# A change to a kernel

A Trainium2 kernel in Tile for eight cores. Each change is traced through the code before it is run; then its result is given, and at the end why.

## The inputs

From the reference program:

~~~python
D_MODEL = 1024
BATCH = 1
SEQ = 256
DEPTH = 2
N_META = 16
HEAD_DIM = 64
N_Q_HEADS = 8
N_KV_HEADS = 2
GROUP = N_Q_HEADS // N_KV_HEADS
ATTN_WIDTH = N_Q_HEADS * HEAD_DIM
KV_WIDTH = N_KV_HEADS * HEAD_DIM
WINDOW = 128
BLOCK = 128
CONV_CH = D_MODEL // 2
CONV_WIDTH = 31
N_BUCKETS = 32
MAX_DISTANCE = 128
D_FF = 2816
N_EXPERTS = 8
TOP_K = 2
D_EXPERT = 1408
N_DENSE = (DEPTH + 1) // 2
N_MOE = DEPTH // 2
ALPHA = (2 * DEPTH) ** 0.25
BETA = (8 * DEPTH) ** -0.25
LN_EPS = 1e-5
Q_END = ATTN_WIDTH
K_END = Q_END + KV_WIDTH
V_END = K_END + KV_WIDTH
GLU_END = V_END + 2 * CONV_CH
GA_END = GLU_END + D_MODEL
GC_END = GA_END + D_MODEL
IN_WIDTH = GC_END
kernel_name = "hybrid_swa_conformer_moe_deepnorm"
_drawn_inputs = setup_float32
def setup_float32(seed: int = 0) -> dict:
    key = jax.random.key(0)
    ks = iter(jax.random.split(key, 32))
    n = lambda shape, s: jax.random.normal(next(ks), shape, jnp.float32) * s
    D = D_MODEL
    return {
        "x": n((BATCH, SEQ, D), 1.0),
        "meta_tokens": n((N_META, D), 1.0),
        "emb_ln_g": 1.0 + n((D,), 0.02),
        "emb_ln_b": n((D,), 0.02),
        "rel_bias": n((N_BUCKETS, N_Q_HEADS), 0.5),
        "w_in": n((DEPTH, D, IN_WIDTH), D ** -0.5),
        "conv_dw": n((DEPTH, CONV_WIDTH, CONV_CH), CONV_WIDTH ** -0.5),
        "conv_b": n((DEPTH, CONV_CH), 0.02),
        "conv_ln_g": 1.0 + n((DEPTH, CONV_CH), 0.02),
        "conv_ln_b": n((DEPTH, CONV_CH), 0.02),
        "sinks": n((DEPTH, N_Q_HEADS), 0.5),
        "w_attn_proj": n((DEPTH, ATTN_WIDTH, D), ATTN_WIDTH ** -0.5),
        "w_conv_proj": n((DEPTH, CONV_CH, D), CONV_CH ** -0.5),
        "w_out": n((DEPTH, D, D), BETA * D ** -0.5),
        "ln1_g": 1.0 + n((DEPTH, D), 0.02),
        "ln1_b": n((DEPTH, D), 0.02),
        "ffn_w_gate": n((N_DENSE, D, D_FF), D ** -0.5),
        "ffn_w_up": n((N_DENSE, D, D_FF), D ** -0.5),
        "ffn_w_down": n((N_DENSE, D_FF, D), BETA * D_FF ** -0.5),
        "router": n((N_MOE, D, N_EXPERTS), D ** -0.5),
        "moe_w_gate": n((N_MOE, N_EXPERTS, D, D_EXPERT), D ** -0.5),
        "moe_w_up": n((N_MOE, N_EXPERTS, D, D_EXPERT), D ** -0.5),
        "moe_w_down": n((N_MOE, N_EXPERTS, D_EXPERT, D), BETA * D_EXPERT ** -0.5),
        "ln2_g": 1.0 + n((DEPTH, D), 0.02),
        "ln2_b": n((DEPTH, D), 0.02),
    }
def setup_float32(seed=0):
    import zlib
    import numpy as np
    out = dict(_drawn_inputs(seed))
    spreads = {}
    factors = {'conv_b': 4.655, 'conv_ln_g': 14.124, 'conv_ln_b': 14.635, 'sinks': 8.0, 'rel_bias': 2.727}
    for name, (base, spread) in spreads.items():
        noise = np.random.default_rng([zlib.crc32(name.encode()), seed]).standard_normal(out[name].shape)
        drawn = base * np.exp(spread * noise) if base else spread * noise
        out[name] = __import__('jax').numpy.asarray(drawn.astype(out[name].dtype))
    for name, factor in factors.items():
        out[name] = (out[name] * factor).astype(out[name].dtype)
    return out
def setup_inputs():
    return {k: jnp.asarray(v).astype(jnp.bfloat16) for k, v in setup_float32(0).items()}
~~~

## The kernel

This version passes the check below.

~~~python
import math
import ml_dtypes
import numpy as np
import concourse.bass as bass
from concourse import mybir
BF = mybir.dt.bfloat16
F32 = mybir.dt.float32
I32 = mybir.dt.int32
AF = mybir.ActivationFunctionType
OP = mybir.AluOpType
AX = mybir.AxisListType
G8 = [list(range(8))]
ALPHA = float((2 * 2) ** 0.25)
EPS = 1e-5
MASK = -30000.0
ORDER = "212101110101120221111010100100010101110001011110000010110001011100000011001000110100100010010111110100100111101000111011000110001000101010011001011011101111"
ALL = ("core_a", "core_b", "hbm")
def input_shard_spec():
    return {
        "rel_bias": (None, ALL),
        "conv_dw": (None, None, ALL),
        "conv_b": (None, ALL),
        "conv_ln_g": (None, ALL),
        "conv_ln_b": (None, ALL),
        "sinks": (None, ALL),
        "w_attn_proj": (None, None, ALL),
        "w_conv_proj": (None, None, ALL),
        "w_out": (None, ALL, None),
        "ffn_w_gate": (None, None, ALL),
        "ffn_w_up": (None, None, ALL),
        "ffn_w_down": (None, ALL, None),
        "moe_w_gate": (None, ALL, None, None),
        "moe_w_up": (None, ALL, None, None),
        "moe_w_down": (None, ALL, None, None),
    }
def _bucket(d):
    n = np.maximum(d, 0)
    nf = np.maximum(n, 1).astype(np.float32)
    large = 16 + (np.log(nf / np.float32(16)) / np.float32(np.log(128 / 16)) * 16).astype(np.int32)
    return np.where(n < 16, n, np.minimum(large, 31))
def _onehot():
    j = np.arange(256)
    jm = np.arange(144)
    dists = [127 - j, 255 - j, 143 - jm, 271 - jm]
    banded = [True, True, False, False]
    cols = []
    for d, banded_ in zip(dists, banded):
        m = np.zeros((33, len(d)), np.float32)
        b = _bucket(d)
        bad = ((d < 0) | (d >= 128)) if banded_ else np.zeros(len(d), bool)
        for i in range(len(d)):
            m[32 if bad[i] else b[i], i] = 1.0
        cols.append(m)
    return np.concatenate(cols, 1)
def kernel(tc, ins, outs):
    nc = tc.nc
    from contextlib import ExitStack
    with ExitStack() as es:
        cp = es.enter_context(tc.tile_pool(name="const", bufs=1))
        wp = es.enter_context(tc.tile_pool(name="wts", bufs=1))
        sp = es.enter_context(tc.tile_pool(name="work", bufs=1))
        gp = es.enter_context(tc.tile_pool(name="gath", bufs=1))
        pp = es.enter_context(tc.tile_pool(name="ps", bufs=4, space=bass.MemoryType.PSUM))
        dp = es.enter_context(tc.tile_pool(name="dram", bufs=1, space=bass.MemoryType.DRAM))
        _Kernel(nc, tc, ins, outs, cp, wp, sp, gp, pp, dp).run()
class _Kernel:
    def __init__(self, nc, tc, ins, outs, cp, wp, sp, gp, pp, dp):
        self.nc, self.tc, self.ins, self.outs = nc, tc, ins, outs
        self.cp, self.wp, self.sp, self.gp, self.pp, self.dp = cp, wp, sp, gp, pp, dp
        self.ncoll = 0
    def mm_ps(self, g):
        return self.pp.tile([128, 512], F32, tag=f"mm{g}", bufs=2, name="mm")
    def st_ps(self, g):
        return self.pp.tile([128, 512], F32, tag=f"st{g}", bufs=1, name="st")
    def tp_ps(self, g, n):
        return self.pp.tile([128, n], BF, tag=f"tp{g}", bufs=1, name="tp")
    def wk(self, g, shape, dt, name, tag=None):
        return self.sp.tile(shape, dt, name=name, tag=(tag or name) + str(g))
    def rsqrt(self, out, x, a, e, p=slice(0, 128)):
        nc = self.nc
        nc.scalar.activation(out, x.bitcast(I32), AF.Exp, scale=self.seed_scale, bias=self.seedb[p])
        nc.vector.tensor_tensor(a, out, out, OP.mult)
        nc.vector.tensor_tensor(e, a, x, OP.mult)
        nc.vector.tensor_scalar(a, e, 0.375, -1.25, OP.mult, OP.add)
        nc.vector.tensor_tensor(a, a, e, OP.mult)
        nc.vector.scalar_tensor_tensor(out, a, 1.875, out, OP.add, OP.mult)
    def sig2(self, out, t, x):
        self.nc.vector.scalar_tensor_tensor(out, t, 1.0, x, OP.add, OP.mult)
    def coll(self, src, dst, inc_kw, feed=0):
        tc = self.tc
        self.ncoll += 1
        with tc.collective(
            replica_groups=G8, shared_outs=[dst], sems=1, stream=f"x{self.ncoll}"
        ) as cc:
            (r,) = cc.sems
            inc = cc.remote_dma_broadcast_einops(dst, src, remote_sem=r, **inc_kw)
            trig = cc.last_trigger
            cc.wait_inc(r, inc, acquire=[dst])
        while self.lazy and feed > 0:
            size, fn = self.lazy.pop(0)
            feed -= size
            d = fn()
            tc.add_manual_dep(
                d.ins, trig.ins.name,
                mybir.DependencyInfo(mybir.DependencyClass.Sync, mybir.DependencyReason.DATA),
                reason="weights behind the exchange",
            )
    def allgather(self, src, dims, dt, name, tag, feed):
        e = self.gp.tile([128, 8] + dims, dt, name=name, tag=tag)
        self.coll(src, e[:].rearrange("p r a b -> p r (a b)") if len(dims) == 2 else e[:],
                  dict(repeat="R p f -> S p R f"), feed)
        return e
    def interleave(self, gens):
        free = {}
        step = 0
        live = [[t, i, gen, None] for i, (t, gen) in enumerate(gens)]
        while live:
            ready = [e for e in live if e[1] == int(ORDER[step])] if step < len(ORDER) else [e for e in live if e[3] is None or e[3] in self.flags]
            e = min(ready, key=lambda e: (max(e[0], self.flags.get(e[3], 0.0)) + 1.5 * (e[1] == 1), e[1]))
            step += 1
            now = max(e[0], self.flags.get(e[3], 0.0))
            e[3] = None
            self.now = now
            try:
                spec = next(e[2])
            except StopIteration:
                live.remove(e)
                continue
            for eng, cost in spec:
                if eng == "W":
                    e[3] = cost
                elif eng == "F":
                    self.flags[cost] = now
                elif eng == "L":
                    now += cost
                else:
                    now = max(now, free.get(eng, 0.0)) + cost
                    free[eng] = now
                    now += 0.15
            e[0] = now
    def load_consts(self):
        nc, ins, cp, sp = self.nc, self.ins, self.cp, self.sp
        bf = ml_dtypes.bfloat16
        eye = np.eye(128, dtype=np.float32)
        i64 = np.concatenate([np.eye(64), np.eye(64)], 0).astype(np.float32)
        packed = np.concatenate([eye[::-1], i64], 1).astype(bf)
        idc = nc.inline_tensor(eye.astype(bf), name="id_const")
        pk = nc.inline_tensor(np.ascontiguousarray(packed), name="pk_const")
        oh = nc.inline_tensor(np.ascontiguousarray(_onehot().astype(bf)), name="oh_const")
        xa = sp.tile([128, 1024], BF, name="xa", tag="gt0")
        xm = sp.tile([16, 1024], BF, name="xm", tag="part0")
        xb = sp.tile([128, 1024], BF, name="xb", tag="gt1")
        self.xs = [xa, xm, xb]
        idt = cp.tile([128, 128], BF, name="idt")
        nc.scalar.preload_act_table_set("exp_and_others")
        rb = cp.tile([33, 1], BF, name="rb")
        nc.vector.memset(rb[:], MASK)
        ohs = sp.tile([33, 800], BF, name="ohs", tag="mact1")
        ve = cp.tile([16, 128], BF, name="ve")
        put = nc.sync.dma_start
        put(out=xa[:], in_=ins["x"][0, 0:128])
        put(out=xm[:], in_=ins["meta_tokens"][:, :])
        put(out=idt[:], in_=idc[:, :])
        put(out=rb[0:32, :], in_=ins["rel_bias"][:, :])
        put(out=ohs[:], in_=oh[:, :])
        put(out=ve[0:8, :], in_=ins["emb_ln_g"].rearrange("(k p) -> k p", p=128))
        put(out=ve[8:16, :], in_=ins["emb_ln_b"].rearrange("(k p) -> k p", p=128))
        put(out=xb[:], in_=ins["x"][0, 128:256])
        self.ident = idt[:]
        self.ve = ve
        small = nc.gpsimd.dma_start
        self.seed_scale = -0.5 * math.log(2.0) / 2**23
        self.seedb = cp.tile([128, 1], F32, name="seedb")
        nc.vector.memset(self.seedb[:], 0.5 * math.log(2.0) * (127 - 0.043))
        self.ones = cp.tile([128, 128], BF, name="ones")
        nc.vector.memset(self.ones[:], 1.0)
        self.avg = cp.tile([128, 128], BF, name="avg")
        nc.vector.memset(self.avg[:], 1.0 / 1024)
        self.cavg = cp.tile([128, 1], BF, name="cavg")
        nc.vector.memset(self.cavg[:], 1.0 / 512)
        self.pk = cp.tile([128, 192], BF, name="pk")
        small(out=self.pk[:], in_=pk[:, :])
        self.rev = self.pk[:, 0:128]
        self.i64 = self.pk[:, 128:192]
        dws = []
        for l in range(2):
            d = cp.tile([16, 128], BF, name=f"dwr{l}")
            nc.vector.memset(d[:], 0.0)
            dws.append(d)
        def dwload(l):
            small(out=dws[l][0:15, :], in_=ins["conv_dw"][l, 0:30].rearrange("(a b) c -> a (b c)", b=2))
            small(out=dws[l][15:16, 0:64], in_=ins["conv_dw"][l, 30:31])
        dwload(0)
        self.vt = cp.tile([96, 128], BF, name="vt")
        nc.vector.memset(self.vt[:], 0.0)
        self.snk = cp.tile([1, 2], BF, name="snk")
        def vecload():
            small(out=self.snk[:], in_=ins["sinks"].rearrange("a b -> b a"))
            row = 64
            for nm in ("conv_b", "conv_ln_g", "conv_ln_b"):
                small(out=self.vt[row:row + 2, 64:128], in_=ins[nm][:, :])
                row += 2
            row = 0
            for nm in ("ln1_g", "ln1_b", "ln2_g", "ln2_b"):
                small(out=self.vt[row:row + 16, :], in_=ins[nm].rearrange("l (k p) -> (l k) p", p=128))
                row += 16
            dwload(1)
        self.vecload = vecload
        self.consts2 = (dws, ohs, rb)
    def bias_consts(self):
        nc, cp, sp = self.nc, self.cp, self.sp
        dws, ohs, rb = self.consts2
        gv = cp.tile([1, 800], BF, name="gv")
        for o, n in ((0, 512), (512, 288)):
            ps = self.st_ps(1)
            nc.tensor.matmul(ps[0:1, 0:n], lhsT=rb[:], rhs=ohs[:, o:o + n], start=True, stop=True)
            nc.scalar.copy(gv[:, o:o + n], ps[0:1, 0:n])
        gd = self.dp.tile([1, 800], BF, name="gd")
        nc.scalar.dma_start(out=gd[:], in_=gv[:])
        self.gd = gd
        self.vecload()
    def hank_load(self):
        gd = self.gd
        self.hank = self.cp.tile([128, 288], BF, name="hank")
        for so, n, st, do in ((0, 128, 256, 0), (512, 16, 144, 256)):
            base = gd[0:1, so:so + n]
            src = bass.AP(tensor=base.tensor, offset=base.offset, ap=[[1, 128], [st, 2], [1, n]])
            self.nc.scalar.dma_start(out=self.hank[:, do:do + 2 * n].rearrange("p (a b) -> p a b", a=2), in_=src)
    def bias_mats(self):
        nc, cp = self.nc, self.cp
        ps = self.st_ps(1)
        nc.tensor.matmul(ps[:, 0:288], lhsT=self.rev, rhs=self.hank[:], start=True, stop=True)
        self.bm = [cp.tile([128, 144], BF, name="bm0"), cp.tile([128, 272], BF, name="bm1")]
        nc.scalar.copy(self.bm[0][:, 0:16], ps[:, 256:272])
        nc.scalar.copy(self.bm[0][:, 16:144], ps[:, 0:128])
        nc.scalar.copy(self.bm[1][:, 0:16], ps[:, 272:288])
        nc.scalar.copy(self.bm[1][:, 16:144], ps[:, 128:256])
        nc.scalar.copy(self.bm[1][:, 144:272], ps[:, 0:128])
    def vec_consts(self):
        nc, cp = self.nc, self.cp
        ps = self.tp_ps(1, 96)
        nc.tensor.transpose(ps[:, 0:96], self.vt[:], self.ident[0:96, 0:96])
        self.vec = cp.tile([128, 96], F32, name="vec")
        nc.vector.tensor_copy(self.vec[:], ps[:, 0:96])
        self.cvh = cp.tile([128, 4], F32, name="cvh")
        nc.vector.tensor_scalar(self.cvh[:], self.vec[:, 66:70], 0.5, None, OP.mult)
        self.avec = cp.tile([128, 64], F32, name="avec")
        nc.vector.tensor_scalar(self.avec[:], self.vec[:, 0:64], ALPHA, None, OP.mult)
    def conv_consts(self, l):
        nc, cp = self.nc, self.cp
        dws, _, _ = self.consts2
        ps = self.tp_ps(1, 16)
        nc.tensor.transpose(ps[:, 0:16], dws[l][:], self.ident[0:16, 0:16])
        col = cp.tile([128, 16], F32, name=f"dwc{l}")
        nc.vector.tensor_scalar(col[:], ps[:, 0:16], 0.5, None, OP.mult)
        dg = cp.tile([128, 16, 64], BF, name=f"diag{l}")
        nc.gpsimd.tensor_tensor(
            dg[:],
            self.i64.unsqueeze(1).broadcast_to([128, 16, 64]),
            col[:].unsqueeze(2).broadcast_to([128, 16, 64]),
            OP.mult,
        )
        self.diag.append(dg)
    def load_weights(self):
        nc, tc, ins, wp = self.nc, self.tc, self.ins, self.wp
        pid = nc.sync.partition_id()
        kv = pid // 4
        self.win, self.wac, self.wo = [], [], []
        dma = nc.sync.dma_start
        self.lazy = []
        def later(size, out, in_):
            self.lazy.append((size, lambda: dma(out=out, in_=in_)))
        chain = []
        def now(size, out, in_):
            d = dma(out=out, in_=in_)
            if len(chain) >= 4:
                tc.add_manual_dep(
                    d.ins, chain[-4].ins.name,
                    mybir.DependencyInfo(mybir.DependencyClass.Sync, mybir.DependencyReason.DATA),
                    reason="short weight queue",
                )
            chain.append(d)
        def win(l, put):
            t = wp.tile([128, 8, 576], BF, name=f"win{l}")
            src = ins["w_in"][l].rearrange("(k p) f -> p k f", p=128)
            o = 0
            for st, n in ((pid * 64 + 768, 64), (pid * 64 + 1280, 64), (kv * 64 + 512, 64), (kv * 64 + 640, 64),
                          (pid * 64, 64), (pid * 128 + 1792, 128), (pid * 128 + 2816, 128)):
                put(n * 2 / 128 * 0.73, t[:, :, o:o + n], src[:, :, bass.ds(st, n)])
                o += n
            self.win.append(t)
        def proj(l, put):
            t = wp.tile([128, 8, 128], BF, name=f"wac{l}")
            put(0.73, t[0:64], ins["w_attn_proj"][l].rearrange("(r d) f -> d r f", d=64))
            put(0.73, t[64:128], ins["w_conv_proj"][l].rearrange("(r d) f -> d r f", d=64))
            self.wac.append(t)
            t = wp.tile([128, 1, 1024], BF, name=f"wo{l}")
            put(0.75, t[:, 0], ins["w_out"][l])
            self.wo.append(t)
        win(0, now)
        proj(0, now)
        self.fg = wp.tile([128, 8, 384], BF, name="fg")
        self.fu = wp.tile([128, 8, 384], BF, name="fu")
        self.fd = wp.tile([128, 3, 1024], BF, name="fd")
        for t, nm in ((self.fg, "ffn_w_gate"), (self.fu, "ffn_w_up")):
            nc.vector.memset(t[:, :, 352:384], 0.0)
            src = ins[nm][0].rearrange("(k p) f -> p k f", p=128)
            for k in (0, 4):
                now(1.09, t[:, k:k + 4, 0:352], src[:, k:k + 4])
        nc.vector.memset(self.fd[96:128, 2, :], 0.0)
        now(1.59, self.fd[:, 0:2, :], ins["ffn_w_down"][0, 0:256].rearrange("(k p) f -> p k f", p=128))
        now(0.6, self.fd[0:96, 2, :], ins["ffn_w_down"][0, 256:352])
        win(1, now)
        proj(1, later)
        self.rt = wp.tile([128, 8, 8], BF, name="rt")
        now(0.1, self.rt[:], ins["router"][0].rearrange("(k p) e -> p k e", p=128))
        self.mg = wp.tile([128, 8, 1408], BF, name="mg")
        self.mu = wp.tile([128, 8, 1408], BF, name="mu")
        self.md = wp.tile([128, 11, 1024], BF, name="md")
        for k in range(8):
            for t, nm in ((self.mg, "moe_w_gate"), (self.mu, "moe_w_up")):
                src = ins[nm][0, 0].rearrange("(k p) f -> p k f", p=128)
                later(1.09, t[:, k:k + 1], src[:, k:k + 1])
        src = ins["moe_w_down"][0, 0].rearrange("(k p) f -> p k f", p=128)
        for k in range(11):
            later(0.8, self.md[:, k:k + 1], src[:, k:k + 1])
    def startup(self):
        nc, gp, cp = self.nc, self.gp, self.cp
        xa, xm, xb = self.xs
        vps = self.tp_ps(1, 96)
        nc.tensor.transpose(vps[:, 0:16], self.ve[:], self.ident[0:16, 0:16])
        vec = self.vece = cp.tile([128, 16], F32, name="vece")
        for g, T in ((0, 144), (1, 128)):
            self.h[g] = gp.tile([128, 8, T], BF, name=f"hin{g}", tag=f"eQ{g}")
        mv = cp.tile([128, 2, 3], F32, name="mv")
        rs = cp.tile([128, 4, 3], F32, name="ers")
        nc.vector.memset(mv[:], 1.0)
        junk = self.wk(1, [128, 1024], BF, "junk", tag="part")
        bs = self.wk(0, [128, 2, 6], F32, "bs")
        def act_stats(x, n, i):
            nc.scalar.activation(junk[0:n], x[0:n], AF.Copy, scale=1.0 / 1024, accum_out=mv[0:n, 0, i:i + 1])
            nc.scalar.activation(junk[0:n], x[0:n], AF.Square, scale=1.0 / 32, accum_out=rs[0:n, 3, i:i + 1])
        def var(n, i):
            nc.vector.tensor_tensor(rs[0:n, 2, i:i + 1], mv[0:n, 0, i:i + 1], mv[0:n, 0, i:i + 1], OP.mult)
            nc.vector.tensor_tensor(mv[0:n, 1, i:i + 1], rs[0:n, 3, i:i + 1], rs[0:n, 2, i:i + 1], OP.subtract)
        def norm(x, n, i):
            nc.vector.tensor_scalar(x[0:n, :], x[0:n, :], mv[0:n, 0, i:i + 1], rs[0:n, 1, i:i + 1], OP.subtract, OP.mult)
        def tp4(x, n, k, ps):
            for j in range(4):
                nc.tensor.transpose(ps[:, j * n:j * n + n], x[0:n, (k + j) * 128:(k + j + 1) * 128], self.ident[0:n, 0:n])
        def evac(g, c0, kk, ps, act):
            o = self.h[g][:, kk, c0:c0 + 128]
            src = ps[:, (kk % 4) * 128:(kk % 4) * 128 + 128]
            if act:
                nc.scalar.activation(o, src, AF.Identity, bias=vec[:, 8 + kk:9 + kk], scale=vec[:, kk:kk + 1])
            else:
                nc.vector.tensor_scalar(o, src, vec[:, kk:kk + 1], vec[:, 8 + kk:9 + kk], OP.mult, OP.add)
        mmt = lambda g: self.pp.tile([128, 512], BF, tag=f"mm{g}", bufs=2, name="mmt")
        act_stats(xm, 16, 1)
        for j in range(2):
            nc.vector.bn_stats(bs[:, j, :], xa[:, j * 512:(j + 1) * 512])
        nc.vector.bn_aggr(mv[:, :, 0], bs[:])
        var(16, 1)
        nc.vector.tensor_scalar(rs[:, 0, 0:2], mv[:, 1, 0:2], EPS, None, OP.add)
        self.rsqrt(rs[:, 1, 0:2], rs[:, 0, 0:2], rs[:, 2, 0:2], rs[:, 3, 0:2])
        act_stats(xb, 128, 2)
        norm(xa, 128, 0)
        norm(xm, 16, 1)
        nc.vector.tensor_copy(vec[:], vps[:, 0:16])
        self.conv_consts(0)
        pa = [self.tp_ps(0, 512), mmt(0)]
        for i in range(2):
            tp4(xa, 128, 4 * i, pa[i])
        pm = mmt(0)
        for k in range(8):
            nc.tensor.transpose(pm[:, k * 16:k * 16 + 16], xm[0:16, k * 128:(k + 1) * 128], self.ident[0:16, 0:16])
        var(128, 2)
        for k in (1, 3, 5, 7):
            evac(0, 16, k, pa[k // 4], True)
        for k in (0, 2, 4, 6):
            evac(0, 16, k, pa[k // 4], False)
        hm = self.wk(0, [128, 8, 16], F32, "hm", tag="z")
        c = lambda i: vec[:, i:i + 8].unsqueeze(2).broadcast_to([128, 8, 16])
        nc.vector.tensor_tensor(hm[:], pm[:, 0:128].rearrange("p (k n) -> p k n", n=16), c(0), OP.mult)
        nc.vector.tensor_tensor(self.h[0][:, :, 0:16], hm[:], c(8), OP.add)
        nc.vector.tensor_scalar(rs[:, 0, 2:3], mv[:, 1, 2:3], EPS, None, OP.add)
        self.rsqrt(rs[:, 1, 2:3], rs[:, 0, 2:3], rs[:, 2, 2:3], rs[:, 3, 2:3])
        norm(xb, 128, 2)
        self.bias_consts()
        def finish_b():
            pb = [self.tp_ps(1, 512), mmt(1)]
            for i in range(2):
                tp4(xb, 128, 4 * i, pb[i])
                yield (("P", 0.5),)
            for k in range(8):
                evac(1, 0, k, pb[k // 4], k % 2 == 1)
                if k % 2:
                    yield (("D", 0.25),)
        self.finish_b = finish_b
    def own_embed(self, g):
        m = 18 if g == 0 else 16
        hs = self.gp.tile([128, 8, m], F32, name=f"hs0{g}", tag=f"hs{g}", bufs=2)
        for d0, w, base in (((2, 16, 16), (0, 2, 0)) if g == 0 else ((0, 16, 0),)):
            self.nc.vector.tensor_scalar(hs[:, :, d0:d0 + w], self.h[g][:, :, bass.ds(self.pidv * w + base, w)], ALPHA,
                                         None, OP.mult)
        self.hs[g] = hs
    def hk(self, l, g, k, real=False):
        h = self.h[g]
        if l == 0:
            return h[:, k, :]
        return h[:, :, k, 2:18] if (real and g == 0) else h[:, :, k, :]
    def own_ln(self, g, ps, scale, hs, n, gi, bi, name, last=False):
        nc, gp = self.nc, self.gp
        z = self.wk(g, [128, 8, n], F32, f"z{n}", tag="z")
        zb = self.wk(g, [128, 2, 8, n], BF, f"zb{n}", tag="zb2")
        nc.vector.scalar_tensor_tensor(z[:], ps.rearrange("p (k n) -> p k n", n=n), scale, hs, OP.mult, OP.add)
        nc.scalar.activation(zb[:, 1], z[:], AF.Square)
        nc.vector.tensor_copy(zb[:, 0], z[:])
        st = self.st_ps(g)
        sv = st[:, 0:2 * n].rearrange("p (a n) -> p a n", a=2)
        for k in range(8):
            nc.tensor.matmul(sv, lhsT=self.avg[:], rhs=zb[:, :, k, :], start=k == 0, stop=k == 7)
        yield (("D", 0.2), ("A", 0.2), ("P", 0.2))
        q = self.wk(g, [128, 6, n], F32, f"lq{n}", tag="lq")
        m, m2, x, r, a, e = (q[:, i] for i in range(6))
        b = lambda v: v.unsqueeze(1).broadcast_to([128, 8, n])
        c = lambda v, i: v[:, i:i + 8].unsqueeze(2).broadcast_to([128, 8, n])
        nc.vector.tensor_copy(m, sv[:, 0])
        nc.vector.tensor_tensor(m2, m, m, OP.mult)
        nc.vector.scalar_tensor_tensor(x, sv[:, 1], EPS, m2, OP.add, OP.subtract)
        nc.vector.tensor_tensor(z[:], z[:], b(m), OP.subtract)
        nc.scalar.activation(r, x.bitcast(I32), AF.Exp, scale=self.seed_scale, bias=self.seedb[:])
        nc.vector.tensor_tensor(a, r, r, OP.mult)
        nc.vector.tensor_tensor(e, a, x, OP.mult)
        nc.vector.tensor_scalar(a, e, 0.375, -1.25, OP.mult, OP.add)
        nc.vector.tensor_tensor(a, a, e, OP.mult)
        nc.vector.tensor_tensor(z[:], z[:], c(self.vec, gi), OP.mult)
        nc.vector.scalar_tensor_tensor(r, a, 1.875, r, OP.add, OP.mult)
        nc.vector.tensor_tensor(z[:], z[:], b(r), OP.mult)
        hb = self.wk(g, [128, 8, n], BF, f"hb{n}", tag="hb")
        nc.vector.tensor_tensor(hb[:], z[:], c(self.vec, bi), OP.add)
        yield (("D", 0.6), ("A", 0.2), ("D", 1.5))
        self.ln_out = hb, z, (name, n, bi)
    def keep_h(self, g):
        _, z, (name, n, bi) = self.ln_res[g]
        hn = self.gp.tile([128, 8, n], F32, name=name, tag=f"hs{g}", bufs=2)
        self.nc.vector.scalar_tensor_tensor(
            hn[:], z[:], ALPHA, self.avec[:, bi:bi + 8].unsqueeze(2).broadcast_to([128, 8, n]), OP.mult, OP.add
        )
        self.hs[g] = hn
    def mixer(self, l, g):
        nc, sp, gp = self.nc, self.sp, self.gp
        S = self.S[l]
        W = self.win[l]
        T = 144 if g == 0 else 128
        t0 = 0 if g == 0 else 144
        off = 16 if (l == 1 and g == 0) else 0
        Tq = T - off
        mixed = l == 1 and g == 0
        inter = l == 0 and g == 0
        rj = lambda ap, j: ap.rearrange("p (r j) -> p r j", j=j)
        def nat(dst, d0, src):
            if not mixed:
                return [(dst[:, d0:d0 + T], src)]
            s = rj(src, 18)
            return [(rj(dst[:, d0 + 16:d0 + 144], 16), s[:, :, 2:18]), (rj(dst[:, d0:d0 + 16], 2), s[:, :, 0:2])]
        def proj(ps, c0, n, real=False):
            t = ps if l == 0 else rj(ps, 18 if (mixed and not real) else 16)
            for k in range(8):
                nc.tensor.matmul(t, lhsT=W[:, k, c0:c0 + n], rhs=self.hk(l, g, k, real), start=k == 0, stop=k == 7)
        pv, pk = self.mm_ps(g), self.mm_ps(g)
        proj(pv[:, 0:T], 0, 128)
        yield (("P", 1.0),)
        proj(pk[:, 0:T], 128, 128)
        th = self.wk(g, [64, 144], F32, "th")
        nc.scalar.activation(th[:, 0:T], pv[64:128, 0:T], AF.Tanh, scale=0.5)
        X, kv, V = S["X"], S["kv"], S["V"]
        for (d, s), (_, t) in zip(nat(X[0:64], 30 + t0, pv[0:64, 0:T]), nat(X[0:64], 30 + t0, th[:, 0:T])):
            self.sig2(d, t, s)
        nc.scalar.copy(X[64:128, 29 + t0:29 + t0 + T], X[0:64, 30 + t0:30 + t0 + T])
        yield (("P", 1.0), ("F", f"x{l}{g}"), ("W", f"x{l}0"))
        for d, s in nat(kv, t0, pk[:, 0:T]):
            nc.vector.tensor_copy(d, s)
        hi = slice(64, 128)
        c0 = t0 + off
        ps = self.mm_ps(g)
        for i in range(15):
            nc.tensor.matmul(ps[64:128, 0:Tq], lhsT=self.diag[l][:, i, :], rhs=X[:, 2 * i + c0:2 * i + c0 + Tq],
                             start=i == 0, stop=False)
        nc.tensor.matmul(ps[64:128, 0:Tq], lhsT=self.diag[l][0:64, 15, :], rhs=X[0:64, 30 + c0:30 + c0 + Tq],
                         start=False, stop=True)
        yield (("P", 1.9),)
        zc = self.wk(g, [128, 144], F32, "zc")
        cb = self.vec[hi, 64 + l:65 + l]
        zb = self.wk(g, [128, 2, 144], BF, "zb")
        nc.vector.tensor_scalar(zb[hi, 0, 0:Tq], ps[hi, 0:Tq], cb, None, OP.add)
        nc.scalar.activation(zb[hi, 1, 0:Tq], ps[hi, 0:Tq], AF.Square, bias=cb)
        nc.vector.tensor_scalar(zc[hi, 0:Tq], ps[hi, 0:Tq], cb, None, OP.add)
        pq = self.mm_ps(g)
        proj(pq[0:64, 0:Tq], 256, 64, True)
        yield (("P", 1.0),)
        ns = 2 if inter else 1
        st = self.st_ps(g)
        for a in range(2):
            nc.tensor.matmul(st[:, a * ns:a * ns + 1], lhsT=zb[hi, a, Tq - 128:Tq], rhs=self.cavg[hi, :], start=True, stop=True)
            if inter:
                nc.tensor.matmul(st[0:16, 2 * a + 1:2 * a + 2], lhsT=zb[hi, a, 0:16], rhs=self.cavg[hi, :], start=True, stop=True)
        tp = self.tp_ps(g, 128)
        vsrc = kv[hi, t0:t0 + T]
        if g == 0:
            nc.tensor.transpose(tp[0:16, 0:64], vsrc[:, 0:16], self.ident[hi, 64:128])
            nc.tensor.transpose(tp[:, 64:128], vsrc[:, 16:144], self.ident[hi, 64:128])
        else:
            nc.tensor.transpose(tp[:, 0:64], vsrc, self.ident[hi, 64:128])
        qT = self.wk(g, [64, 144], BF, "qT")
        nc.scalar.activation(qT[:, 0:Tq], pq[0:64, 0:Tq], AF.Copy, scale=0.125)
        if g == 0:
            nc.scalar.copy(V[0:16, 0, :], tp[0:16, 0:64])
            nc.scalar.copy(V[:, 1, :], tp[:, 64:128])
        else:
            nc.scalar.copy(V[:, 2, :], tp[:, 0:64])
        if inter:
            sb = self.cst0
            nc.vector.tensor_copy(sb[:, 0:4:2], st[:, 0:4:2])
            nc.vector.tensor_copy(sb[0:16, 1:4:2], st[0:16, 1:4:2])
        else:
            sb = self.wk(g, [128, 2], F32, "cst")
            nc.vector.tensor_copy(sb[:], st[:, 0:2])
        sg = self.allgather(sb[:], [2 * ns], F32, f"sg{l}{g}", f"csg{g}", 1.5)
        self.flags[f"sg{l}{g}"] = self.now + 3.0
        yield (("P", 0.3), ("A", 0.3), ("F", f"kv{l}{g}"), ("W", f"kv{l}0" if l or g else "bias"))
        send = self.wk(g, [128, 144], BF, "send")
        nk = 144 if g == 0 else 272
        real_dst, meta_dst = send[:, 0:128], None
        if inter:
            s3 = rj(send[:, :], 18)
            real_dst, meta_dst = s3[:, :, 2:18], s3[:, :, 0:2]
        tiles = [(16 - off if g == 0 else 0, 128, nk)]
        if inter:
            tiles.append((0, 16, 16))
        tail = [None]
        for q0, nq, nkk in tiles:
            sc = self.mm_ps(g)
            nc.tensor.matmul(sc[0:nq, 0:nkk], lhsT=qT[:, q0:q0 + nq], rhs=kv[0:64, 0:nkk], start=True, stop=False)
            bm = self.bm[g][:, 0:nkk] if nq == 128 else self.bm[0][:, 16:32]
            nc.tensor.matmul(sc[0:nq, 0:nkk], lhsT=self.ident[:, 0:nq], rhs=bm, start=False, stop=True)
            nc.tensor.matmul(sc[0:nq, nkk:nkk + 1], lhsT=self.ones[0:1, 0:nq], rhs=self.snk[:, l:l + 1], start=True, stop=True)
            yield (("P", 0.4),)
            nm = self.wk(g, [128, 1], F32, "nm")
            nc.vector.tensor_reduce(nm[0:nq], sc[0:nq, 0:nkk + 1], AX.X, OP.max, negate=True)
            P = self.wk(g, [128, 273], BF, "P")
            sm = self.wk(g, [128, 1], F32, "sm")
            nc.scalar.activation(P[0:nq, 0:nkk + 1], sc[0:nq, 0:nkk + 1], AF.Exp, bias=nm[0:nq], accum_out=sm[0:nq])
            yield (("D", 0.3), ("A", 0.4))
            nc.vector.reciprocal(sm[0:nq], sm[0:nq])
            nc.vector.tensor_scalar(P[0:nq, 0:nkk], P[0:nq, 0:nkk], sm[0:nq], None, OP.mult)
            chunks = [(0, 0, 16)]
            if nkk > 16:
                chunks.append((1, 16, 128))
            if nkk > 144:
                chunks.append((2, 144, 128))
            tp = self.tp_ps(g, 384)
            PT = self.wk(g, [128, 3, 128], BF, "PT")
            for c, o, n in chunks:
                nc.tensor.transpose(tp[0:n, c * 128:c * 128 + nq], P[0:nq, o:o + n], self.ident[0:nq, 0:nq])
            yield (("D", 0.4), ("P", 0.3))
            nc.vector.tensor_copy(PT[0:16, 0, 0:nq], tp[0:16, 0:nq])
            if len(chunks) > 1:
                nc.scalar.copy(PT[:, 1:len(chunks), :], tp[:, 128:128 * len(chunks)].rearrange("p (a b) -> p a b", b=128))
            po = self.st_ps(g)
            for i, (c, o, n) in enumerate(chunks):
                nc.tensor.matmul(po[0:64, 0:nq], lhsT=V[0:n, c, :], rhs=PT[0:n, c, 0:nq], start=i == 0,
                                 stop=i == len(chunks) - 1)
            yield (("A", 0.3), ("P", 0.3))
            if nq == 128:
                nc.scalar.copy(real_dst[0:64], rj(po[0:64, 0:128], 16) if inter else po[0:64, 0:128])
            else:
                nc.scalar.copy(meta_dst[0:64], rj(po[0:64, 0:16], 2))
        pg = self.mm_ps(g)
        for j in range(2):
            proj(pg[:, j * Tq:(j + 1) * Tq], 320 + 128 * j, 128, True)
        tg = self.wk(g, [128, 2, 144], F32, "tg")
        if inter:
            for j in range(2):
                t3, p1 = rj(tg[:, j, :], 18), pg[:, j * 144:(j + 1) * 144]
                nc.scalar.activation(t3[:, :, 2:18], rj(p1[:, 16:144], 16), AF.Tanh, scale=0.5)
                nc.scalar.activation(t3[:, :, 0:2], rj(p1[:, 0:16], 2), AF.Tanh, scale=0.5)
        else:
            nc.scalar.activation(tg[:, :, 0:Tq], pg[:, 0:2 * Tq].rearrange("p (a b) -> p a b", a=2), AF.Tanh, scale=0.5)
        if l == 0:
            self.own_embed(g)
        else:
            self.keep_h(g)
        yield (("A", 0.2), ("W", f"sg{l}{g}"))
        q = self.wk(g, [128, 7, ns], F32, f"cq{ns}", tag="cq")
        nc.vector.tensor_reduce(q[:, 0:2].rearrange("p a b -> p (a b)"), sg[:].rearrange("p r f -> p f r"), AX.X, OP.add)
        nc.vector.tensor_tensor(q[:, 2], q[:, 0], q[:, 0], OP.mult)
        nc.vector.scalar_tensor_tensor(q[:, 3], q[:, 1], EPS, q[:, 2], OP.add, OP.subtract)
        self.rsqrt(q[:, 4], q[:, 3], q[:, 5], q[:, 6])
        yield (("D", 0.5), ("A", 0.2), ("D", 0.8))
        st = self.st_ps(g)
        for a, row in ((0, 0), (1, 4)):
            o = a * Tq
            nc.tensor.matmul(st[hi, o + Tq - 128:o + Tq], lhsT=q[:, row, 0:1].broadcast_to([128, 64]), rhs=self.identf[:],
                             start=True, stop=True)
            if inter:
                nc.tensor.matmul(st[hi, o:o + 16], lhsT=q[0:16, row, 1:2].broadcast_to([16, 64]),
                                 rhs=self.identf[0:16, 0:16], start=True, stop=True)
        yield (("P", 0.6),)
        m2 = self.wk(g, [128, 144], F32, "cm2")
        v = (hi, slice(0, Tq))
        nc.vector.tensor_tensor(zc[v], zc[v], st[hi, 0:Tq], OP.subtract)
        nc.vector.tensor_tensor(zc[v], zc[v], st[hi, Tq:2 * Tq], OP.mult)
        nc.scalar.activation(m2[v], zc[v], AF.Tanh, scale=self.cvh[hi, l:l + 1], bias=self.cvh[hi, 2 + l:3 + l])
        nc.vector.tensor_scalar(zc[v], zc[v], self.cvh[hi, l:l + 1], self.cvh[hi, 2 + l:3 + l], OP.mult, OP.add)
        yield (("D", 0.6), ("A", 0.4))
        if inter:
            for d, lo, n, j in ((real_dst, 16, 128, 16), (meta_dst, 0, 16, 2)):
                self.sig2(d[hi], rj(m2[hi, lo:lo + n], j), rj(zc[hi, lo:lo + n], j))
        else:
            self.sig2(send[v], m2[v], zc[v])
        e = self.allgather(send[:, 0:Tq], [Tq], BF, f"e2{l}{g}", f"eP{g}", 1.5)
        yield (("D", 0.3), ("L", 2.2))
        ya, yc = self.mm_ps(g), self.mm_ps(g)
        for r in range(8):
            nc.tensor.matmul(ya[:, 0:Tq], lhsT=self.wac[l][0:64, r, :], rhs=e[0:64, r, :], start=r == 0, stop=r == 7)
            nc.tensor.matmul(yc[:, 0:Tq], lhsT=self.wac[l][64:128, r, :], rhs=e[64:128, r, :], start=r == 0, stop=r == 7)
        yield (("P", 1.2),)
        m1 = self.wk(g, [128, 144], F32, "m1")
        m3 = self.wk(g, [128, 144], F32, "m3")
        mix = self.wk(g, [128, 1, 144], BF, "mix")
        self.sig2(m1[:, 0:Tq], tg[:, 0, 0:Tq], ya[:, 0:Tq])
        self.sig2(m3[:, 0:Tq], tg[:, 1, 0:Tq], yc[:, 0:Tq])
        nc.vector.tensor_tensor(mix[:, 0, 0:Tq], m1[:, 0:Tq], m3[:, 0:Tq], OP.add)
        yield (("D", 0.8),)
        yield from self.down(l, g, mix[:, :, 0:Tq], self.wo[l], 1, Tq, f"e3{l}{g}")
        n = Tq // 8
        hs = self.hs[g]
        o = hs.shape[2] - n
        yield from self.own_ln(g, self.down_ps[g], 0.5, hs[:, :, o:o + n], n, 8 * l, 16 + 8 * l, f"h1{l}{g}")
        self.ln_res[g] = self.ln_out
        hb = self.ln_out[0]
        self.h[g] = self.allgather(hb[:].rearrange("p k n -> p (k n)"), [8, n], BF, f"e4{l}{g}", f"eR{g}", 1.5)
        if l == 1:
            if g == 0:
                self.rtf = self.cp.tile([128, 8, 8], F32, name="rtf")
                nc.scalar.copy(self.rtf[:], self.rt[:])
            self.route(g, self.ln_out[1])
        self.keep_h(g)
        yield (("L", 2.2),)
    def down(self, l, g, act, wd, nb, T, name):
        nc, gp = self.nc, self.gp
        n8 = T // 8
        part = self.wk(g, [128, 8, 8, n8], BF, f"part{T}", tag="part")
        pv = part[:].rearrange("p s k n -> p k s n")
        per = 512 // T
        for i, j0 in enumerate(range(0, 8, per)):
            n = min(per, 8 - j0)
            ps = self.mm_ps(g)
            for j in range(n):
                for b in range(nb):
                    nc.tensor.matmul(ps[:, j * T:(j + 1) * T], lhsT=wd[:, b, (j0 + j) * 128:(j0 + j + 1) * 128],
                                     rhs=act[:, b, :], start=b == 0, stop=b == nb - 1)
            src = ps[:, 0:n * T].rearrange("p (a s b) -> p a s b", s=8, b=n8)
            if i % 2:
                nc.vector.tensor_copy(pv[:, j0:j0 + n], src)
            else:
                nc.scalar.copy(pv[:, j0:j0 + n], src)
            yield (("P", 0.07 * n * nb), ("A", 0.0))
        e = gp.tile([128, 8, T], BF, name=name, tag=f"eP{g}")
        self.coll(part[:].rearrange("p s k n -> p s (k n)"), e[:], dict(rearrange="R p S f -> S p R f"), 1.5)
        yield (("D", 0.6), ("L", 2.2))
        ps = self.mm_ps(g)
        for r in range(8):
            nc.tensor.matmul(ps[:, 0:T], lhsT=self.ident, rhs=e[:, r, :], start=r == 0, stop=r == 7)
        self.down_ps[g] = ps[:, 0:T]
        yield (("P", 0.7),)
    def after(self, l, g, n):
        yield from self.own_ln(g, self.down_ps[g], 1.0, self.hs[g][:], n, 32 + 8 * l, 48 + 8 * l, f"h2{l}{g}", l == 1)
        self.ln_res[g] = self.ln_out
        hb = self.ln_out[0]
        if l == 0:
            self.h[g] = self.allgather(hb[:].rearrange("p k n -> p (k n)"), [8, n], BF, f"e6{l}{g}", f"eQ{g}", 1.5)
            yield (("L", 2.2),)
        else:
            yield from self.store(g, hb)
    def ffn(self, g):
        nc = self.nc
        T = 144 if g == 0 else 128
        act = self.wk(g, [128, 3, T], BF, f"fact{T}", tag="fact")
        pg, pu = self.mm_ps(g), self.mm_ps(g)
        t = self.wk(g, [128, 3 * T], F32, f"ft{T}", tag="ft")
        for ps, w in ((pg, self.fg), (pu, self.fu)):
            for b in range(3):
                o = ps[:, b * T:(b + 1) * T].rearrange("p (r j) -> p r j", r=8)
                for k in range(8):
                    nc.tensor.matmul(o, lhsT=w[:, k, b * 128:(b + 1) * 128], rhs=self.h[g][:, :, k, :], start=k == 0,
                                     stop=k == 7)
            yield (("P", 2.0),)
            if ps is pg:
                nc.scalar.activation(t[:], pg[:, 0:3 * T], AF.Tanh, scale=0.5)
                self.sig2(t[:], t[:], pg[:, 0:3 * T])
        nc.vector.scalar_tensor_tensor(act[:].rearrange("p a b -> p (a b)"), t[:], 0.5, pu[:, 0:3 * T], OP.mult, OP.mult)
        yield (("D", 0.5),)
        yield from self.down(0, g, act, self.fd, 3, T, f"e50{g}")
        yield from self.after(0, g, T // 8)
    def route(self, g, z):
        nc, gp = self.nc, self.gp
        h = self.wk(g, [128, 8, 16], F32, "hf")
        nc.vector.tensor_tensor(h[:], z[:], self.vec[:, 24:32].unsqueeze(2).broadcast_to([128, 8, 16]), OP.add)
        ps = self.st_ps(g)
        for k in range(8):
            nc.tensor.matmul(ps[0:16, 0:8], lhsT=h[:, k, :], rhs=self.rtf[:, k, :], start=k == 0, stop=k == 7)
        q = self.wk(g, [16, 40], F32, "rq")
        lg, top, ex, cw, s = q[:, 0:8], q[:, 8:16], q[:, 16:24], q[:, 24:32], q[:, 32:40]
        nc.vector.tensor_copy(lg, ps[0:16, 0:8])
        nc.vector.max(top, lg)
        nc.vector.tensor_scalar(s[:, 0:1], top[:, 0:1], -1.0, None, OP.mult)
        nc.scalar.activation(ex, lg, AF.Exp, bias=s[:, 0:1])
        nc.scalar.activation(s[:, 1:2], top[:, 1:2], AF.Exp, bias=s[:, 0:1])
        nc.vector.tensor_scalar(s[:, 1:2], s[:, 1:2], 1.0, None, OP.add)
        nc.vector.reciprocal(s[:, 2:3], s[:, 1:2])
        nc.vector.scalar_tensor_tensor(cw, lg, top[:, 1:2], ex, OP.is_ge, OP.mult)
        nc.vector.tensor_scalar(cw, cw, s[:, 2:3], 0.5, OP.mult, OP.mult)
        cg = gp.tile([128, 8], F32, name=f"cg{g}")
        self.coll(cw, cg[:], dict(repeat="R p f -> S (R p) f"))
        self.cw[g] = cg
    def moe(self, g):
        nc = self.nc
        act = self.wk(g, [128, 11, 128], BF, "mact")
        crep = self.wk(g, [128, 128], F32, "crep")
        T = 128
        h = self.h[g]
        for b0 in range(0, 11, 4):
            n = min(4, 11 - b0)
            pg, pu = self.mm_ps(g), self.mm_ps(g)
            for ps, w in ((pg, self.mg), (pu, self.mu)):
                for b in range(n):
                    o = ps[:, b * T:(b + 1) * T].rearrange("p (r j) -> p r j", r=8)
                    for k in range(8):
                        nc.tensor.matmul(o, lhsT=w[:, k, (b0 + b) * 128:(b0 + b + 1) * 128],
                                         rhs=h[:, :, k, :], start=k == 0, stop=k == 7)
                yield (("P", n * 0.45),)
                if b0 == 0 and ps is pg:
                    mine = self.wk(g, [128, 1], F32, "mine")
                    nc.vector.tensor_copy(mine[:], self.cw[g][:, bass.ds(self.pidv, 1)])
                    st = self.st_ps(g)
                    nc.tensor.matmul(st[:, 0:128], lhsT=mine[:].broadcast_to([128, 128]), rhs=self.identf[:], start=True,
                                     stop=True)
                    nc.vector.tensor_copy(crep[:], st[:, 0:128])
                if ps is pg:
                    t = self.wk(g, [128, 512], F32, "gt")
                    nc.scalar.activation(t[:, 0:n * T], pg[:, 0:n * T], AF.Tanh, scale=0.5)
                    self.sig2(t[:, 0:n * T], t[:, 0:n * T], pg[:, 0:n * T])
                    t3 = t[:, 0:n * T].rearrange("p (a b) -> p a b", b=T)
                    nc.vector.tensor_tensor(t3, t3, crep[:].unsqueeze(1).broadcast_to([128, n, T]), OP.mult)
            u3 = pu[:, 0:n * T].rearrange("p (a b) -> p a b", b=T)
            nc.vector.tensor_tensor(act[:, b0:b0 + n, :], t3, u3, OP.mult)
        yield (("D", 0.6),)
        yield from self.down(1, g, act, self.md, 11, 128, f"e51{g}")
        yield from self.after(1, g, 16)
    def store(self, g, hb):
        nc, gp = self.nc, self.gp
        ps = self.tp_ps(g, 1024)
        for k in range(8):
            nc.tensor.transpose(ps[0:16, k * 128:(k + 1) * 128], hb[:, k, :], self.ident)
        o = self.wk(g, [16, 1024], BF, "o", tag="part")
        nc.vector.tensor_copy(o[:, 0:512], ps[0:16, 0:512])
        nc.scalar.copy(o[:, 512:1024], ps[0:16, 512:1024])
        e = gp.tile([128, 1024], BF, name=f"e6o{g}", tag=f"eQ{g}")
        self.coll(o[:], e[:], dict(repeat="R p f -> S (R p) f"))
        nc.sync.dma_start(out=self.outs[0][0, g * 128:(g + 1) * 128, :], in_=e[:])
        yield (("L", 2.0),)
    def group(self, g):
        if g == 1:
            yield from self.finish_b()
        yield from self.mixer(0, g)
        yield from self.ffn(g)
        yield from self.mixer(1, g)
        if g == 0:
            while self.lazy:
                self.lazy.pop(0)[1]()
        yield from self.moe(g)
    def consts(self):
        nc, cp = self.nc, self.cp
        self.vec_consts()
        self.hank_load()
        yield (("P", 0.1), ("D", 0.3))
        yield (("L", 3.5),)
        self.bias_mats()
        yield (("P", 0.3), ("A", 0.7), ("F", "bias"))
        yield (("L", 4.0),)
        self.conv_consts(1)
        yield (("D", 0.1),)
    def run(self):
        nc, tc, cp, gp = self.nc, self.tc, self.cp, self.gp
        E = mybir.EngineType
        self.flags = {}
        self.now = 0.0
        self.diag = []
        self.h, self.hs, self.cw, self.ln_res, self.down_ps = ([None, None] for _ in range(5))
        with tc.manual_schedule(engines={E.PE, E.Activation, E.DVE}):
            self.load_consts()
            self.load_weights()
            self.pidv = nc.vector.partition_id()
            self.cst0 = cp.tile([128, 4], F32, name="cst0")
            nc.vector.memset(self.cst0[:], 0.0)
            self.S = []
            for l in range(2):
                self.S.append({
                    "X": gp.tile([128, 304], BF, name=f"X{l}"),
                    "kv": gp.tile([128, 272], BF, name=f"kv{l}"),
                    "V": gp.tile([128, 3, 64], BF, name=f"V{l}"),
                })
                nc.vector.memset(self.S[l]["X"][:, 0:30], 0.0)
            self.identf = cp.tile([128, 128], F32, name="identf")
            nc.gpsimd.tensor_copy(self.identf[:], self.ident)
            self.startup()
            self.interleave([(11.0, self.group(0)), (11.8, self.group(1)), (12.5, self.consts())])
~~~

## The check

Each version is built for the chip and then run in the instruction-level simulator with its race detector on. The run must end, and the outputs must be finite and agree with the reference within bounds. A version can fail by a data race, a semaphore race, a deadlock, NaN or inf, wrong values, a read of memory that it has not written, or a refusal by the build. The simulator fills memory that was never written with NaN and refuses most reads of bytes that still belong to an earlier tile. Tile gives a tile its slot at its first write; tiles of one tag take their slots in the order in which the code first writes them, while other ready work may be reordered; a deadlock over slots is found when the kernel is built. The race detector takes semaphore waits and drains, with what follows from them, as order. Queue order serves between TensorE's matmuls and transposes, except in the row-tile case below; on another engine it does not order a compute instruction's write after an earlier compute instruction's read, whatever the distance. It also counts as data races, when nothing orders them, two engines on one PSUM bank and 32-partition quadrant, reads included; two matmuls from different row tiles of one tiling mode into one bank and quadrant; and two Pool instructions in which different Q7 cores both read or both write the same 16 partitions, the cores being counted from each operand's start partition. A wait on an engine's compute instruction covers its earlier compute instructions. Most reads of SBUF or PSUM bytes last written under another tensor's name are refused, padding included.

## Change 1, to the kernel above

~~~diff
--- before.py
+++ after.py
@@ -13,7 +13,7 @@
 ALPHA = float((2 * 2) ** 0.25)
 EPS = 1e-5
 MASK = -30000.0
-ORDER = "212101110101120221111010100100010101110001011110000010110001011100000011001000110100100010010111110100100111101000111011000110001000101010011001011011101111"
+ORDER = "220111011201210102121002110010010000010101101000001010011100101010010000011011001000001100010010001001011011101011101110101011011010101010101011101011011101111"
 ALL = ("core_a", "core_b", "hbm")
 def input_shard_spec():
     return {
@@ -784,8 +784,10 @@
     def consts(self):
         nc, cp = self.nc, self.cp
         self.vec_consts()
+        yield (("P", 0.1), ("D", 0.3))
+        yield (("L", 1.5),)
         self.hank_load()
-        yield (("P", 0.1), ("D", 0.3))
+        yield (("A", 0.1),)
         yield (("L", 3.5),)
         self.bias_mats()
         yield (("P", 0.3), ("A", 0.7), ("F", "bias"))
~~~

### Trace

1. Hunks.
   - Hunk 1 replaces the string `ORDER`, which picks which of generators 0 (`group(0)`), 1 (`group(1)`), 2 (`consts`) emits next. It sets the emission order on PE, Activation and DVE, so it touches the order over tags `mm*`, `st*`, `tp*`, `X`, `kv`, `V`, the collectives and `lazy`.
   - Hunk 2 gives `consts` two yields ahead of `hank_load` and one after it, moving `hank_load` (Activation-queue DMA, `gd` to `hank`) into its own turn.

2. Can `ready` be empty, so that `min(ready, ...)` raises? That occurs if `ORDER` names a finished generator. Yields of `mixer(0,0)`: 5, two tiles at 4 (8), 1, 6, `down` at T=144 with `per`=3 (3+2), `own_ln` 2, last 1: 28. The other mixers have one tile and `per`=4: 23. `ffn(0)`: 3+5+3=11; `ffn(1)`: 10. `moe`: 6+1+4+2+1=14. Group 0: 28+11+23+14=76. Group 1: `finish_b` 6, then 23+10+23+14=76. `consts` now yields 7. The string in tens has zeros 2,3,5,7,7,5,6,6,7,7,4,3,4,5,3,2 = 76, ones 5,4,4,3,3,5,4,4,3,3,6,7,6,5,7,7 = 76, and seven twos: 159 characters. Only the three StopIteration calls remain, and every `e[3]` is then None. No empty list.

3. The forced branch ignores "W" flags, so is anything read before it is made? First steps (position: call):
   - 0: `vec_consts`; 1: empty; 2: M1 of group 0; 3–5: `finish_b` 1–3; 6: group 0 writes `X`; 7, 8: `finish_b` 4, 5; 9: `hank_load`; 10: group 0 conv and `kv`; 11: `finish_b` 6; 12: empty; 13: group 1 M1; 14: group 0 `zc` (reads `vec`); 15: group 1 `X`; 16: group 0 `V` and `sg`; 17: `bias_mats`; 18: group 1 conv; 20: group 1 `zc`; 21: group 0 scores; 23: `conv_consts(1)`; 24: group 1 `V`; 25: group 1 scores.
   - `self.bm` is made at 17, first read at 21. `hank` is written at 9, read at 17. `X` for group 1's halo is written at 6, read at 18. `V[0:16,0]` is written at 16, read by group 1 at 37. All in order.

4. Layer 1: group 0 reaches `X[1]` at its call 41, within positions 70–79 (41 zeros by 79). Group 1's conv is its call 42, in positions 100–109 (38 ones by 99). `diag[1]` exists from position 23. `rtf` is made in group 0's call 62, by position 119 (62 zeros); group 1's call 62 falls in 130–139. The layer 1 reads are covered.

5. Are lazy weights traced before use? `wac1` and `wo1` (0.73, 0.73, 0.75) leave at the first exchange. `mg`/`mu`/`md` need 8+6 more feeding exchanges; group 0 flushes `self.lazy` in its call 63 (positions 120–129), before group 1's `moe` at its call 63 (140 or later). This closes on `self.lazy.pop(0)[1]()`.

6. Could tags shared between `consts` and group 1 deadlock over slots? `tp1`: `vec_consts` takes and drains it at 0; `finish_b`'s `pb[0]` lives 3 to 7; `conv_consts(1)` takes and drains it at 23; group 1's M5 uses it inside 24; the P transposes use it from 31. No lifetime straddles another. `st1`: `bias_mats` takes and drains it inside 17; group 1's first use is 24. `mm1`: `pb[1]` ends at 11, M1 starts at 13. All other tags that more than one tile takes belong to one group, whose own order is unchanged. Each slot wait points backwards in emission order.

7. Row tiles and banks: `conv_consts(1)` writes `tp1` from rows 0–15, M5 then from rows 64–127. The Trainium skill's PSUM page makes different row tiles into one bank dangerous. Between them `nc.vector.tensor_scalar(col[:], ps[:, 0:16], ...)` reads the first tile, and the slot's next writer waits for that read. The bank is therefore ordered by a wait. `bias_mats` in `st1` is drained by its `nc.scalar.copy` lines likewise.

8. The moved DMA: `hank_load` reads `gd`, written by `nc.scalar.dma_start(out=gd[:], in_=gv[:])` in startup. The Trainium skill's DMA page says one queue does not order a read after an earlier write, so the completion wait is needed; Tile derives it from the accesses to `gd`, and the hand-built AP names the same tensor. Its highest index is 127+256+127=510 in the first block and 512+127+144+15=798 in the second, inside 800. The move only puts more work between write and read.

9. Shared Python state: `self.ln_out` is set and read in one turn with no yield between; `ncoll` gives each exchange a distinct stream. All cores emit the same order, so exchanges match across cores.

10. No fault found. The riskiest access is the scores' read of `self.bm` at 21, closed by `bias_mats` at 17, with `hank` loaded at 9. The forecast is that the version passes.

Verdict before the run: it passes the check (chance of passing: 90 in 100).

### Result

The version passed the check.

## Why change 1 passed

A near version deadlocked:

~~~text
concourse.bass_interp.DeadlockException: Deadlock detected!
Tile e300_735 (needed by I-737, InstRemoteDMABroadcastHostgenTriggerAnt from kernel.py::92) is waiting for a slot of tag 'eP0' of pool 'gath' (bufs=1); all of that tag's slots are held by e200_642.
Tile e301_781 (needed by I-783, InstRemoteDMABroadcastHostgenTriggerAnt from kernel.py::92) is waiting for a slot of tag 'eP1' of pool 'gath' (bufs=1); all of that tag's slots are held by e201_651.
Tile tp_305 (needed by I-306, InstMatmult from kernel.py::242) is waiting for a slot of tag 'tp1' of pool 'ps' (bufs=1); all of that tag's slots are held by tp_299.
[cut]
~~~

From that version to this one:

~~~diff
--- before.py
+++ after.py
@@ -14,5 +14,5 @@
 EPS = 1e-5
 MASK = -30000.0
-ORDER = "121210010111012202122110110101000100100100101001010011000011110010100001110100110101100000000001010100111110100001110101101011010001010010101011101011001111111"
+ORDER = "220111011201210102121002110010010000010101101000001010011100101010010000011011001000001100010010001001011011101011101110101011011010101010101011101011011101111"
 ALL = ("core_a", "core_b", "hbm")
 def input_shard_spec():
~~~

The near version broke at tag `tp1`, which has `bufs=1`. It is shared by the startup code, `vec_consts`, `conv_consts(1)` and group 1: its P transposes, V transposes, the transposes in `store`, and `pb = [self.tp_ps(1, 512), mmt(1)]` in `finish_b`. `run` schedules under `manual_schedule` for PE, Activation and DVE, so the emission order of `ORDER` becomes their queue order.

The near version's string opens `1212`. `finish_b` therefore fills `pb[0]` first, and `vec_consts` asks for `tp1` next. Its transpose needs the slot, which is freed only when `evac` has read `pb[0]`. Its reads with `k` 0 and 2 come in later turns, behind `nc.vector.tensor_copy(self.vec[:], ps[:, 0:96])` on DVE, which waits for that transpose. The loop closes. The message says so: tile `tp_305`, needed by an InstMatmult from line 242, waits for `tp1`, held by `tp_299`. Line 242 is the transpose in `vec_consts`, and the tile of `tp1` made just before it in that order is `pb[0]`. The `eP0` and `eP1` lines are likely consequences.

The new string opens `2201`, so `vec_consts` takes and drains `tp1` at position 0. `pb[0]` lives from 3 to 7, and `conv_consts(1)` runs whole at 23. No lifetime overlaps.

The rule, from the code and the message, is that the reads which drain a tile of a single-slot tag should be emitted before the next owner's first write: a read queued behind work that waits for that owner never runs.

The trace in hindsight. Step 6 decided it. It set out the `tp1` lifetimes in emission order and closed each with "No lifetime straddles another", which is what the near version's order breaks. Steps 2 to 4 supplied the positions; recounted, 159 characters, 76 zeros, 76 ones and seven twos agree, and so do the call positions. 

Step 10 named the read of `self.bm` as the riskiest access, although the near run broke at `tp1`; step 6 had already closed that place. The result settles, in the simulator only, the completion wait on `gd` in step 8, which rested on Tile's tracking. No chip run is shown.

To carry over. When a fixed emission order over engines is rewritten, list for each tag with `bufs=1` that two generators share the turn of the first write and the turn of the last read, and check that no other owner's turn falls between.
